# A change to a kernel

A Trainium2 kernel in raw Bass. Each change is traced through the code before it is run; then its result is given, and at the end why.

## The inputs

From the reference program:

~~~python
D_MODEL = 1024
BATCH = 1
SEQ = 512
DEPTH = 2
CHUNK = 64
Q_BLOCK = 128
N_A_LAYERS = DEPTH // 2
N_B_LAYERS = DEPTH - N_A_LAYERS
CONV_WIDTH = 31
D_FF = 4 * D_MODEL
N_HEADS = 8
QK_NOPE_DIM = 128
QK_ROPE_DIM = 64
QK_HEAD_DIM = QK_NOPE_DIM + QK_ROPE_DIM
V_HEAD_DIM = 128
Q_LORA_RANK = 384
KV_LORA_RANK = 256
ROPE_BASE = 10000.0
RMS_EPS = 1e-6
LN_EPS = 1e-5
DEPTH_2 = 1
DN_HEADS = 4
DN_HEAD_DIM = 128
DN_WIDTH = DN_HEADS * DN_HEAD_DIM
DN_QKV_WIDTH = 3 * DN_WIDTH
DN_CONV = 4
DN_CHUNK = 64
SWA_HEADS = 8
SWA_KV_HEADS = 2
SWA_HEAD_DIM = 64
SWA_GROUP = SWA_HEADS // SWA_KV_HEADS
SWA_WIDTH = SWA_HEADS * SWA_HEAD_DIM
SWA_KV_WIDTH = SWA_KV_HEADS * SWA_HEAD_DIM
WINDOW = 128
SWA_BLOCK = 128
REL_BUCKETS = 32
REL_MAX_DIST = 128
N_BRANCHES = 2
D_FF_2 = ((8 * D_MODEL // 3 + 255) // 256) * 256
D_IN = DN_QKV_WIDTH + DN_WIDTH + 2 * DN_HEADS + SWA_WIDTH + 2 * SWA_KV_WIDTH + N_BRANCHES * D_MODEL
EPS = 1e-6
_drawn_inputs = setup_inputs
def setup_inputs(seed=0):
    out = dict(first_inputs(seed))
    for name, value in second_inputs(seed + 1).items():
        if name != "x":
            out[name + "_2"] = value
    return out
def setup_inputs(seed=0):
    import zlib
    import numpy as np
    out = dict(_drawn_inputs(seed))
    spreads = {}
    factors = {'conv_b_pw1': 2.763,
     'conv_ln_b': 2.687,
     'mla_q_norm_g': 3.72,
     'attn_norm_2': 8.0,
     'dn_out_norm_2': 8.0,
     'swa_q_norm_2': 8.0,
     'swa_k_norm_2': 8.0,
     'swa_sinks_2': 200.0,
     'rel_bias_2': 23.291,
     'ffn_norm_2': 7.877}
    for name, (base, spread) in spreads.items():
        noise = np.random.default_rng([zlib.crc32(name.encode()), seed]).standard_normal(out[name].shape)
        drawn = base * np.exp(spread * noise) if base else spread * noise
        out[name] = __import__('jax').numpy.asarray(drawn.astype(out[name].dtype))
    for name, factor in factors.items():
        out[name] = (out[name] * factor).astype(out[name].dtype)
    return out
~~~

## The kernel

This version passes the check below. Parts that the changes do not touch are left out, as marked.

~~~python
import math
from contextlib import ExitStack
import concourse.bass as bass
from concourse import mybir
from concourse.alu_op_type import AluOpType as ALU
F32 = mybir.dt.float32
F32R = mybir.dt.float32r
ACT = mybir.ActivationFunctionType
AX_X = mybir.AxisListType.X
P = 128
SEQ = 512
TT = SEQ // P
# ... lines 13 to 24 left out
DN_H, DN_TAPS, DN_CH = 4, 4, 64
SW_H, SW_D = 8, 64
# ... lines 27 to 53 left out
for _name, _n in (("mix_pre", 16), ("mix_post", 16), ("ffn_pre", 16), ("ffn_post", 16), ("b_pw1", 16),
                  ("b_dw", 8), ("ln_g", 8), ("ln_b", 8), ("b_pw2", 8), ("q_norm", 3), ("kv_in", 8),
                  ("kv_norm", 2), ("attn_norm", 8), ("dn_out", 1), ("ffn_norm", 8), ("swa_q", 1),
                  ("swa_k", 1), ("w_dw", 8 * TAPS), ("dn_conv", 12 * DN_TAPS)):
# ... lines 58 to 88 left out
for _name, _n in (("mix0_pre", 8), ("ln", 8), ("kv", 2), ("q", 3), ("heads", 8), ("attn2", 8), ("swa", 4), ("dn", 4)):
    SPLIT0[_name] = _a
    _a += _n
def runs(first, last, breaks=()):
# ... lines 93 to 100 left out
def build(nc, A, out):
    ctx = ExitStack()
    with ctx:
# ... lines 104 to 115 left out
        Y = sb("Y", [P, DT, SEQ])
        Z = sb("Z", [P, 16, SEQ])
        E = sb("E", [P, 6, SEQ])
        SQ = sb("SQ", [P, 2, SEQ])
# ... lines 120 to 124 left out
        ps = ctx.enter_context(nc.psum_tensor("ps", [P, 8, SEQ], F32))
# ... lines 126 to 136 left out
        def vec(name, i=0):
            return PV[:, VEC[name] + i:VEC[name] + i + 1]
        eps_rms, eps_ln = small[:, 0:1], small[:, 1:2]
        UW = SEQ + PAD
        U = Z[:, 0:9, :].rearrange("p a b -> p (a b)")[:, 0:DT * UW].rearrange("p (t n) -> p t n", n=UW)
        diag = [[Z[:, 9 + j, k * P:(k + 1) * P] for k in range(PE_TAPS)] for j in range(2)]
        last_diag = [Z[:, 11 + i // 4, i % 4 * P:(i % 4 + 1) * P] for i in range(LAST_TAPS)]
        pool_sum, TAP_BANK, ODD_BANK = (E[:, 0, :], E[:, 1, :]), (6, 7), (4, 5)
        product = [E[:, 2 + i % 4, :] for i in range(POOL_TAPS)]
        cos_t, sin_t, rotate = Z[:, 14, :], Z[:, 15, :], Z[:, 13, 0:P]
        V = Z[:, 8:16, :].rearrange("p (t a) n -> p t (a n)", t=TT)
        rope_raw = Z[:, 8:10, :]
        onehot = E[0:BUCKETS + 1, 0, 0:RELW]
        rel_rows = E[0:SW_H, 1, 0:RELW]
        bias = E[:, 0:4, :].rearrange("p a n -> p (a n)").rearrange("p (h n) -> p h n", n=2 * P)
        rel_scratch = nc.dram_tensor("rel_scratch", (SW_H, P, RELW), F32, kind="Internal")
        sv_tok = E[:, 4, :]
        SLOTS, UNIT0, STAT = 16, 32, 0
        UNIT_SCORE, UNIT_TURN, UNIT_OUT = (5, 4), 6, 7
        dn_square = (E[:, 5, :], RS[:, :])
        def slot_bank(s):
            return (2, 3, 1)[s % 3] if s < SLOTS - 1 else STAT
        def slot_chunk(s):
            return START["qkv"] + s // 2
        def unit_keys(u):
            return P if u % 4 == 0 else 2 * P
        def unit_halves(t, u):
            return t.rearrange("p (h n) -> p h n", n=2 * P)[:, :, 0:unit_keys(u)]
        def unit_col(name, u, h=0, n=1):
            return small[:, COLS[name][0] + (2 * u + h) % 8:COLS[name][0] + (2 * u + h) % 8 + n]
        soft_sum, cum_exp = ps[:, STAT, 64:80], ps[:, STAT, 128:144]
        def by_head(t):
            return t.rearrange("p (h n) -> p h n", n=P)
        spread, row_exp, a_mat, a_turn = E[:, 0, :], E[:, 1, :], E[:, 2, :], Y[:, 5, :]
        level_mask = E[:, 0, :]
        qk, kbe = (E[:, 3, :], E[:, 4, :]), E[:, 5, :]
        state, v_new, turn_mask, junk = Y[:, 4, :], Y[:, 2, :], SQ[:, 0, :], SQ[:, 1, :]
        state_w = (by_head(NT[:, 0, :]), by_head(Y[:, 0, :]))
        state_q = (by_head(NT[:, 1, :]), by_head(Y[:, 1, :]))
        swap = K[:, DN_CH:DN_CH + P]
        def own_rows(n):
            return slice(n % 2 * DN_CH, (n % 2 + 1) * DN_CH)
        def other_rows(n):
            return own_rows(n + 1)
        def tile_cols(t):
            return slice(t * P, (t + 1) * P)
        def out_tile(t):
            return Z[:, 0:DN_H, tile_cols(t)]
        def k_rev(t):
            return Z[:, DN_H:2 * DN_H, tile_cols(t)]
        def vb_u(t):
            return Z[:, 2 * DN_H:3 * DN_H, tile_cols(t)]
        inverse = (Y[:, 6, :], Y[:, 7, :])
        HALF = SEQ // 2
        TOK = (slice(0, HALF), slice(HALF, SEQ))
        sq_half = SQ[:, :, :].rearrange("p a (h n) -> p (a h) n", n=HALF)
        presum, PRE_SUMS = NT[:, 0, :], (6, 4, 6, 6, 6)
        LATENT_BANK = 6
        POST = (ps[:, 4, 0:HALF], ps[:, 5, 0:HALF])
        ROWS, KK, KQ, K_TOK, V_TOK, A_TURN, W_BANK, U_BANK = 5, 2, 3, 0, 1, 5, 0, 1
        LEVEL_P, LEVEL_QR = (0, 1), (2, 3)
        WS, STATE, OUT_TURN = 4, 5, 4
        SIDE_GATE, SIDE_TERM = 6, 7
        branch_scratch = nc.dram_tensor("branch_scratch", (DT, P, SEQ), F32, kind="Internal")
        branch_pair = [E[:, 0:2, :], E[:, 2:4, :], E[:, 4:6, :], Y[:, 6:8, :]]
        def bcast_heads(m):
            return m.unsqueeze(1).to_broadcast([P, DN_H, P])
        raw_loaded = [sem("raw_loaded_even"), sem("raw_loaded_odd")]
        hi_ready, lo_ready, chunk_done = sem("hi_ready"), sem("lo_ready"), sem("chunk_done")
        pair_free = [sem("pair_free_even"), sem("pair_free_odd")]
        ones_loaded, vecs_loaded, onehot_loaded = sem("ones_loaded"), sem("vecs_loaded"), sem("onehot_loaded")
# ... lines 208 to 216 left out
        root_ready, root_read = sem("root_ready"), sem("root_read")
# ... lines 218 to 231 left out
        scores_ready, max_ready, probs_ready, probs_scaled, probs_turned, probs_back, pv_done = map(
            sem, ("scores_ready", "max_ready", "probs_ready", "probs_scaled", "probs_turned", "probs_back",
                  "pv_done"))
# ... lines 235 to 254 left out
        def tap(k, j, h=0):
            if isinstance(h, int):
                return vec("w_dw", k * DT + 2 * h + j)
# ... lines 258 to 271 left out
        def post_gain(i):
            name, at = (("mix_post", 0), ("ffn_post", 0), ("mix_post", DT), ("ffn_post", DT))[i]
            return lambda j: vec(name, at + j)
# ... lines 275 to 281 left out
        def rs_pair(tok=slice(0, SEQ)):
# ... lines 283 to 408 left out
        def _(act):
            steps = [0]
            def step(ins):
                steps[0] += 1
                ins.then_inc(act_step, 1)
                act.wait_ge(act_step, steps[0])
# ... lines 415 to 423 left out
            def square(stage, src, j=0):
# ... lines 425 to 427 left out
                act.activation(SQ[:, at % 2, :], src, ACT.Square).then_inc(squares_ready, 1)
            def root(stage, n_feat, eps):
                sums, rt = STAT_BANKS[stage]
                act.wait_ge(squares_summed, SQUARES0[stage] + SQUARES[stage])
                if READS_BEFORE[stage]:
                    act.wait_ge(root_read, READS_BEFORE[stage])
                step(act.activation(ps[:, rt, :], ps[:, sums, :], ACT.Ln, scale=1.0 / n_feat, bias=eps))
                act.activation(ps[:, rt, :], ps[:, rt, :], ACT.Exp, scale=-0.5).then_inc(root_ready, 1)
# ... lines 436 to 440 left out
            def split_heads(name, dst, n=8, j0=0):
                for j in range(j0, j0 + n):
                    act.wait_ge(root_read, READS0[name] + j + 1)
# ... lines 444 to 446 left out
            def boundary(i):
# ... lines 448 to 456 left out
                def post_root_of(half):
                    act.wait_ge(post_summed, 2 * i + half + 1)
                    step(act.activation(POST[half], POST[half], ACT.Ln, scale=1.0 / D, bias=eps_rms))
                    act.activation(POST[half], POST[half], ACT.Exp, scale=-0.5).then_inc(post_root, 1)
                def high(s, j, half):
                    (name, at, hi, _), hi_sem, _, _ = pre_norms(i)[s]
                    act.wait_ge(resid_half, DT * i + DT // 2 * half + j // 2 + 1)
                    act.activation(hi[:, j, TOK[half]], resid[:, j, TOK[half]], ACT.Copy,
                                   scale=vec(name, at + j)).then_inc(hi_sem, 1)
# ... lines 466 to 470 left out
                for m in range(2):
# ... lines 472 to 476 left out
                    for n in range(2):
                        act.activation(SQ[:, n, :], Y[:, 2 * m + n, :], ACT.Square).then_inc(post_sq, 1)
# ... lines 479 to 505 left out
            def pre_root_of(i):
                act.wait_ge(pre_summed, i + 1)
                sums = ps[:, PRE_SUMS[i], :]
                step(act.activation(sums, sums, ACT.Ln, scale=1.0 / D, bias=eps_rms))
# ... lines 510 to 518 left out
            def first_weights(c, half):
                w = slice(half * CW // 2, (half + 1) * CW // 2)
# ... lines 521 to 541 left out
            def sigmoid(j, h=0):
                multiplied(act, c0 + j, h)
                bias_ = (vec("b_pw1", DT + 2 * h + j) if isinstance(h, int) else
                         PV[:, bass.ds(h * 2 + (VEC["b_pw1"] + DT + j), 1)])
                act.activation(SQ[:, j % 2, :], ps[:, 2 * (j % 2) + 1, :], ACT.Sigmoid,
# ... lines 547 to 574 left out
            for j in range(2):
                tap_weights(j, DT // 2 - 1)
                if j:
                    act.wait_ge(shift_summed, 1)
                    step(act.activation(ps[:, SHIFT, :], ps[:, SHIFT, :], ACT.Copy, scale=1.0 / (SHIFT_TILES * P)))
# ... lines 580 to 593 left out
            step(act.activation(ps[:, ROOT, :], ps[:, SUMS, :], ACT.Ln, bias=eps_ln))
            act.activation(ps[:, ROOT, :], ps[:, ROOT, :], ACT.Exp, scale=-0.5).then_inc(root_ready, 1)
            base = SPLIT0["ln"]
            for j in range(DT):
                act.wait_ge(root_read, READS0["ln"] + j + 1)
                if j >= 2:
                    act.wait_ge(split_done, base + j - 1)
                step(act.activation(NT[:, (base + j) % 2, :], Y[:, j, :], ACT.Silu,
                                    scale=vec("ln_g", j), bias=vec("ln_b", j)))
# ... lines 603 to 658 left out
            for m in range(6):
                copy_pair(START["uq"] + m, (SQ[:, :, :], rope_raw)[m] if m < 2 else Y[:, 2 * m - 4:2 * m - 2, :])
# ... lines 661 to 672 left out
            def attend(n_keys, scale, group, dst):
                def back(it):
# ... lines 675 to 678 left out
                    act.activation(SQ[:, it % 2, 0:nk], ps[:, TURN[it % 2], 0:nk], ACT.Copy).then_inc(probs_back, 1)
# ... lines 680 to 708 left out
            root("swa_k0", SW_D, eps_rms)
            root("swa_q0", SW_D, eps_rms)
# ... lines 711 to 713 left out
            root("swa_k1", SW_D, eps_rms)
            root("swa_q1", SW_D, eps_rms)
# ... lines 716 to 721 left out
            def beta_and_softplus():
                step(act.activation(cols("beta"), cols("beta"), ACT.Exp, scale=-1.0))
                step(act.activation(cols("beta"), cols("beta"), ACT.Ln, bias=1.0))
                act.activation(cols("beta"), cols("beta"), ACT.Exp, scale=-1.0).then_inc(ba_ready, 1)
                step(act.activation(cols("soft"), cols("dt_in"), ACT.Abs))
                step(act.activation(cols("soft"), cols("soft"), ACT.Exp, scale=-1.0))
# ... lines 728 to 744 left out
            def unit_back(u):
# ... lines 746 to 748 left out
                act.activation(unit_halves(SQ[:, u % 2, :], u), unit_halves(ps[:, UNIT_TURN, :], u),
# ... lines 750 to 761 left out
            def dn_root_of(i):
                act.wait_ge(dn_summed, i + 1)
                sums = ps[:, STAT, :]
                step(act.activation(sums, sums, ACT.Ln, bias=eps_rms))
# ... lines 766 to 771 left out
            root("swa_q2", SW_D, eps_rms)
            head(START["qkv"] + 1)
            act.wait_ge(rows_loaded, 64)
            root("swa_q3", SW_D, eps_rms)
# ... lines 776 to 804 left out
            def copy_out(n):
                r = other_rows(n)
                act.wait_ge(o_ready, n + 1)
                act.activation(out_tile(n // 2)[r], by_head(ps[r, WS, :]), ACT.Copy).then_inc(o_copied, 1)
            def norm_out(t):
                act.wait_ge(o_copied, 2 * t + 2)
                for h in range(DN_H):
                    ins = act.activation(junk[:, h * P:(h + 1) * P], out_tile(t)[:, h, :], ACT.Square,
                                         accum_out=col("ba", DN_H * t + h))
                step(ins)
                sums = cols("ba")[:, DN_H * t:DN_H * (t + 1)]
                step(act.activation(sums, sums, ACT.Ln, scale=1.0 / P, bias=eps_rms))
                step(act.activation(sums, sums, ACT.Exp, scale=-0.5))
# ... lines 818 to 821 left out
            def side_sigmoid(j):
                act.wait_ge(side_clamped, j + 1)
                step(act.activation(RS[:, :], RS[:, :], ACT.Exp, scale=-1.0))
                step(act.activation(RS[:, :], RS[:, :], ACT.Ln, bias=1.0))
                act.activation(RS[:, :], RS[:, :], ACT.Exp, scale=-1.0).then_inc(side_gated, 1)
            for t in range(TT):
                par = t % 2
                act.wait_ge(rows_summed, t + 1)
                c0 = COLS["state_decay"][0] + 8 * par
                act.activation(small[:, c0:c0 + 8], ps[:, ROWS, DN_CH - 1:SEQ:DN_CH], ACT.Exp)
# ... lines 832 to 835 left out
                act.activation(qk[par], qk[par], ACT.Exp).then_inc(decays_ready, 1)
                act.wait_ge(tokens_turned, t + 1)
                for h in range(DN_H):
                    k, hp = DN_H * t + h, slice(h * P, (h + 1) * P)
                    act.activation(kbe[:, hp], ps[:, K_TOK, hp], ACT.Copy, scale=col("beta_exp", k))
                    act.activation(k_rev(t)[:, h, :], ps[:, K_TOK, hp], ACT.Copy, scale=col("rev_exp", k))
                    ins = act.activation(vb_u(t)[:, h, :], ps[:, V_TOK, hp], ACT.Copy, scale=col("beta", k))
# ... lines 843 to 855 left out
                act.activation(state_w[par], by_head(ps[:, W_BANK, :]), ACT.Copy)
                act.activation(vb_u(t), by_head(ps[:, U_BANK, :]), ACT.Copy).then_inc(wu_copied, 1)
# ... lines 858 to 885 left out
            def out_boundary():
# ... lines 887 to 893 left out
                def high(j, half):
                    added(j // 2, half)
                    act.activation(hi[:, j, TOK[half]], resid[:, j, TOK[half]], ACT.Copy,
                                   scale=vec(name, at + j)).then_inc(hi_sem, 1)
# ... lines 898 to 900 left out
                for m in range(2):
                    head(last - 1 + m)
                    added(m, 0)
                    pre_square(m, slice(0, SEQ))
# ... lines 905 to 934 left out
        def _(dve):
            steps = [0]
            def step(ins):
                steps[0] += 1
                ins.then_inc(dve_step, 1)
                dve.wait_ge(dve_step, steps[0])
            def take_root(stage):
                dve.wait_ge(root_ready, STAGE_NO[stage] + 1)
            def norm_split(name, src, gain, hi, lo, n=8, between=None):
# ... lines 944 to 950 left out
                for j in range(n):
# ... lines 952 to 955 left out
                    dve.scalar_tensor_tensor(out=NT[:, (base + j) % 2, :], in0=src(j), scalar=gain(j),
                                             in1=ps[:, ROOT, :], op0=ALU.mult, op1=ALU.mult).then_inc(root_read, 1)
# ... lines 958 to 966 left out
            def boundary(i, full, evacuate):
# ... lines 968 to 982 left out
                def low(s, j, half):
                    (name, at, hi, lo), hi_sem, lo_sem, base = pre_norms(i)[s]
                    dve.wait_ge(hi_sem, base + DT * half + j + 1)
                    dve.scalar_tensor_tensor(out=lo[:, j, TOK[half]], in0=resid[:, j, TOK[half]], scalar=vec(name, at + j),
                                             in1=hi[:, j, TOK[half]], op0=ALU.mult,
                                             op1=ALU.subtract).then_inc(lo_sem, 1)
                for m in range(2):
# ... lines 990 to 994 left out
                    ins = dve.tensor_tensor(NT[:, m, :], SQ[:, 0, :], SQ[:, 1, :], ALU.add)
                    if m:
                        step(ins)
# ... lines 998 to 1002 left out
                for n in range(2):
                    ins = dve.tensor_tensor(presum[:, TOK[0]], presum[:, TOK[0]], sq_half[:, n, :], ALU.add)
                    if n == 0:
                        step(ins)
# ... lines 1007 to 1050 left out
                for half in range(2):
                    dve.wait_ge(pre_sq, DT * i + DT // 2 * (half + 1))
                    for n in (4, 2, 1):
                        ins = dve.tensor_tensor(Z[:, 0:n, TOK[half]], Z[:, 0:n, TOK[half]], Z[:, n:2 * n, TOK[half]],
                                                ALU.add)
                        if n > 1:
                            step(ins)
# ... lines 1058 to 1066 left out
            for m in range(1, DT // 2):
                dve.wait_ge(squares_ready, 2 * m + 2)
                step(dve.tensor_tensor(Y[:, 0:2, :], Y[:, 0:2, :], Y[:, 2 * m:2 * m + 2, :], ALU.add))
# ... lines 1070 to 1073 left out
            def between_splits(j):
                if j == 0:
                    first_weights_low(0, slice(0, CW // 2), lambda: dve.wait_ge(first_hi, 1), first_lo)
                if j == 3:
                    first_weights_low(0, slice(CW // 2, CW), lambda: dve.wait_ge(hi_ready, 1), lo_ready)
            norm_split("mix0_pre", lambda j: resid[:, j, :], lambda j: vec("mix_pre", j),
                       lambda j: xh[:, j, :], lambda j: xl[:, j, :], between=between_splits)
            first_weights_low(1, slice(0, CW), lambda: dve.wait_ge(hi_ready, 2), lo_ready)
            def gate(j, h=0):
                dve.wait_ge(gate_ready, h * 2 + (j + 1))
                at = j % 2
                if isinstance(h, int):
                    dst, bias_ = U[:, 2 * h + j:2 * h + j + 1, PAD:UW], vec("b_pw1", 2 * h + j)
                else:
                    dst, bias_ = U[:, bass.ds(h * 2 + j, 1), PAD:UW], PV[:, bass.ds(h * 2 + (VEC["b_pw1"] + j), 1)]
                dve.scalar_tensor_tensor(out=dst, in0=ps[:, 2 * at:2 * at + 1, :], scalar=bias_,
                                         in1=SQ[:, at:at + 1, :], op0=ALU.add, op1=ALU.mult).then_inc(pair_free[at], 1)
# ... lines 1091 to 1109 left out
            def tile_sum(j, h, done):
# ... lines 1111 to 1114 left out
                b_dw = vec("b_dw", t) if isinstance(h, int) else PV[:, bass.ds(h * 2 + (VEC["b_dw"] + j), 1)]
# ... lines 1116 to 1177 left out
            for j in range(DT + 1):
                if j < DT:
                    dve.wait_ge(centred, j + 1)
                    dve.tensor_tensor(Y[:, j, :], Y[:, j, :], ps[:, ROOT, :], ALU.mult).then_inc(root_read, 1)
# ... lines 1182 to 1189 left out
            def mix_boundary(i):
                def full(m):
                    c = LAST[i] - 3 + m
                    if i == MIX0:
                        for n in range(2):
                            ins = dve.tensor_scalar(Y[:, 2 * m + n, :], ps[:, pair(c) + n, :], vec("b_pw2", 2 * m + n),
# ... lines 1196 to 1198 left out
                def half_of(m, half):
                    c = LAST[i] - 3 + m
                    if i == MIX0:
                        for n in range(2):
                            ins = dve.tensor_scalar(Y[:, 2 * m + n, TOK[half]], half_bank(c, half)[:, n, :],
                                                    vec("b_pw2", 2 * m + n), None, ALU.add)
# ... lines 1205 to 1265 left out
            norm_split("kv", lambda j: E[:, j, :], lambda j: vec("kv_norm", j), lambda j: xh[:, j, :],
                       lambda j: xl[:, j, :], 2)
            normed_pair(START["latent"] + 2, E[:, 4:6, :], LATENT_BANK)
            norm_split("q", lambda j: E[:, 3 + j, :], lambda j: vec("q_norm", j), lambda j: xh[:, 2 + j, :],
# ... lines 1270 to 1273 left out
            step(dve.memset(E[:, 4:6, :], 0.0))
            def rope(r, src, dsts):
                dve.wait_ge(rotated, r + 1)
                step(dve.tensor_tensor(NT[:, 0, :], ps[:, 6 + r % 2, :], sin_t, ALU.mult))
                step(dve.tensor_tensor(NT[:, 1, :], src, cos_t, ALU.mult))
                for n, (dst, p) in enumerate(dsts):
                    ins = dve.tensor_tensor(dst, NT[p, 0, :], NT[p, 1, :], ALU.add)
                    if n < len(dsts) - 1:
                        step(ins)
                ins.then_inc(roped, 1)
                dve.wait_ge(roped, r + 1)
            rope(0, E[:, 2, :], [(E[0:ROPE, 4, :], slice(0, ROPE)), (E[ROPE:P, 5, :], slice(ROPE, P))])
            for r in range(4):
                rope(r + 1, SQ[:, r, :] if r < 2 else rope_raw[:, r - 2, :], [(E[:, r, :], slice(0, P))])
            def attend(n_keys, group, name):
# ... lines 1289 to 1296 left out
                for it in range(34):
# ... lines 1298 to 1301 left out
                    if now:
                        dve.wait_ge(scores_ready, it + 1)
                        masked = marked(dve.memset(ps[0:DN_CH, bank, nk - DN_CH:nk], -BIG))
# ... lines 1305 to 1312 left out
                        dve.wait_ge(dve_step, largest)
                        dve.tensor_scalar(col("neg_max", k), col("max", k), -(QKD ** -0.5), None,
                                          ALU.mult).then_inc(max_ready, 1)
                    if before:
                        dve.wait_ge(dve_step, inverted)
                        if it >= 4:
                            dve.wait_ge(probs_turned, it - 3)
                        nb = n_keys(it - 2)
                        dve.tensor_scalar(NT[:, it % 2, 0:nb], ps[:, SCORE[(it - 2) % 4], 0:nb], col("row_sum", kb),
                                          None, ALU.mult).then_inc(probs_scaled, 1)
                    if it - 4 >= group and (it - 4) % group == 0:
                        output((it - 4) // group - 1)
                output(32 // group - 1)
            attend(lambda n: (n % 4 + 1) * P, 4, "heads")
            mix_boundary(MIX1)
            ffn(1)
            dve.wait_ge(pre_root, FFN1 + 1)
            normed_halves(START["sk"], Y[:, 4:8:2, :])
            normed_halves(START["sq"], Y[:, 0:2, :])
            norm_split("attn2", lambda j: resid[:, j, :], lambda j: vec("attn_norm", j),
                       lambda j: xh[:, j, :], lambda j: xl[:, j, :],
                       between=lambda j: normed_pair(START["sq"] + 1, Y[:, 2:4, :]) if j == 7 else None)
            def by_tile(name):
                return cols(name).rearrange("p (t n) -> p t n", n=DN_H)
            def all_tiles(name):
                return cols(name).unsqueeze(1).to_broadcast([P, TT, DN_H])
            def query_norm(i):
                take_root(f"swa_q{i}")
                dve.scalar_tensor_tensor(out=Y[:, i, :], in0=Y[:, i, :], scalar=vec("swa_q"),
                                         in1=ps[:, STAT_BANKS[f"swa_q{i}"][1], :],
                                         op0=ALU.mult, op1=ALU.mult).then_inc(root_read, 1)
# ... lines 1344 to 1356 stand in the diff
                dve.wait_ge(scores_ready, UNIT0 + u + 1)
                step(dve.scalar_tensor_tensor(out=scores, in0=scores, scalar=SW_D ** -0.5,
                                              in1=bias[:, 2 * j:2 * j + 2, 2 * P - unit_keys(u):2 * P],
                                              op0=ALU.mult, op1=ALU.add))
                step(dve.reduce_max(unit_col("max", u, 0, 2), scores, AX_X))
                for h in range(2):
                    ins = dve.tensor_scalar(unit_col("neg_max", u, h), unit_col("max", u, h),
                                            col("sinks", 2 * j + h), -1.0, ALU.max, ALU.mult)
                ins.then_inc(max_ready, 1)
            def unit_finish(u):
                dve.wait_ge(probs_ready, UNIT0 + u + 1)
                for h in range(2):
                    ins = dve.tensor_scalar(unit_col("row_sum", u, h), unit_col("row_sum", u, h),
                                            unit_col("sink_exp", u, h), None, ALU.add)
                step(ins)
                step(dve.reciprocal(unit_col("row_sum", u, 0, 2), unit_col("row_sum", u, 0, 2)))
                if u >= 2:
                    dve.wait_ge(probs_turned, UNIT0 + u - 1)
                dve.tensor_tensor(unit_halves(NT[:, u % 2, :], u), unit_halves(ps[:, UNIT_SCORE[u % 2], :], u),
                                  unit_col("row_sum", u, 0, 2).unsqueeze(2).to_broadcast([P, 2, unit_keys(u)]),
                                  ALU.mult).then_inc(probs_scaled, 1)
            def unit_low(j):
                dve.wait_ge(split_hi, SPLIT0["swa"] + j + 1)
                dve.tensor_tensor(hl[:, 4 + j, :], ps[:, UNIT_OUT, :], hh[:, 4 + j, :],
                                  ALU.subtract).then_inc(split_done, 1)
            def dn_tap(s, back):
                c = slot_chunk(s)
                w = vec("dn_conv", 12 * (DN_TAPS - 1 - back) + s)
                src, dst = ps[:, slot_bank(s), 0:SEQ - back], Z[:, s, back:SEQ]
                if back:
                    dve.wait_ge(dn_taps_done, 3 * s + back)
# ... lines 1388 to 1414 left out
            unit_begin(1)
            for s in range(1, SLOTS):
                if s == 1:
                    unit_finish(0)
                if s <= 12:
                    dn_tap(s - 1, 0)
                unit_finish(s)
                if s <= 12:
                    for back in range(1, DN_TAPS):
                        dn_tap(s - 1, back)
                if s == 1:
                    dve.wait_ge(softplus_out, 1)
                    step(dve.scalar_tensor_tensor(out=soft_sum, in0=cols("dt_in"), scalar=0.0, in1=soft_sum,
                                                  op0=ALU.max, op1=ALU.add))
                    dve.scalar_tensor_tensor(out=by_tile("decay"), in0=soft_sum.rearrange("p (t n) -> p t n", n=DN_H),
                                             scalar=-1.0, in1=all_tiles("a_exp"), op0=ALU.mult,
                                             op1=ALU.mult).then_inc(decay_ready, 1)
                if 4 <= s < 12:
                    dn_norm(s - 4)
                if s % 4 == 0:
                    unit_low(s // 4 - 1)
                if s + 1 < SLOTS:
                    unit_begin(s + 1)
                if s == 2:
                    dve.wait_ge(decay_exps, 1)
                    dve.tensor_tensor(cols("beta_exp"), cum_exp, cols("beta"), ALU.mult).then_inc(beta_exp_ready, 1)
            def spread_decay(t):
                k0 = COLS["decay"][0] + DN_H * t
                dve.tensor_copy(by_head(spread), small[:, k0:k0 + DN_H].unsqueeze(2)
                                .to_broadcast([P, DN_H, P])).then_inc(spread_ready, 1)
            spread_decay(0)
            unit_low(3)
            dve.wait_ge(consts_loaded, 16)
            dve.wait_ge(dn_normed, 2 * DN_H)
            step(dve.memset(state, 0.0))
            ident_h = bcast_heads(ident)
            def new_values(n):
                r = own_rows(n)
                dve.wait_ge(ws_ready, n + 1)
                dve.tensor_tensor(by_head(v_new[r, :]), vb_u(n // 2)[r], by_head(ps[r, WS, :]),
                                  ALU.subtract).then_inc(new_ready, 1)
            def new_state(n):
                dve.wait_ge(sum_ready, n + 1)
                for h in range(DN_H):
                    hp = slice(h * P, (h + 1) * P)
                    ins = dve.scalar_tensor_tensor(out=state[:, hp], in0=state[:, hp],
                                                   scalar=col("state_decay", n // 2 % 2 * 8 + 2 * h + n % 2),
                                                   in1=ps[:, STATE, hp], op0=ALU.mult, op1=ALU.add)
                ins.then_inc(state_ready, 1)
            def decayed_queries(t):
                dve.scalar_tensor_tensor(out=state_q[t % 2], in0=out_tile(t),
                                         scalar=float(P) ** -0.5, in1=by_head(row_exp), op0=ALU.mult,
                                         op1=ALU.mult).then_inc(qe_ready, 1)
            def halves(t):
                return t.rearrange("p (h n) -> p h n", n=P)
            def clamp_gate(j):
                dve.wait_ge(side_gate, j + 1)
                if j:
                    dve.wait_ge(branch_stored, 16 * j)
                dve.tensor_scalar(RS[:, :], ps[:, SIDE_GATE, :], -80.0, None, ALU.max).then_inc(side_clamped, 1)
            def branch_term(j):
                c = START["side"] + j
                multiplied(dve, c)
                dve.wait_ge(side_gated, j + 1)
                dve.tensor_tensor(RS[:, :], ps[:, SIDE_TERM, :], RS[:, :], ALU.mult).then_inc(pair_free[c % 2], 1)
            for t in range(TT):
                par = t % 2
                tok = slice(t * P, (t + 1) * P)
                if t:
                    spread_decay(t)
                    branch_term(2 * t - 1)
                dve.wait_ge(row_exp_ready, t + 1)
                for h in range(DN_H):
                    hp = slice(h * P, (h + 1) * P)
                    dve.scalar_tensor_tensor(out=a_mat[:, hp], in0=ps[:, ROWS, hp], scalar=col("cum", DN_H * t + h),
                                             in1=const("decay_mask"), op0=ALU.subtract, op1=ALU.add)
                    ins = dve.scalar_tensor_tensor(out=qk[par][:, hp], in0=ps[:, ROWS, hp],
# ... lines 1492 to 1498 left out
                for h in range(DN_H):
                    hp = slice(h * P, (h + 1) * P)
# ... lines 1501 to 1503 left out
                dve.scalar_tensor_tensor(out=qk[par], in0=ps[:, KQ, :], scalar=float(P) ** -0.5, in1=qk[par],
# ... lines 1505 to 1508 left out
                step(dve.tensor_tensor(by_head(level_mask), by_head(a_mat), bcast_heads(const("inv_mask")[:, 0:P]),
# ... lines 1510 to 1514 left out
                step(dve.tensor_tensor(by_head(turn_mask), by_head(ps[:, A_TURN, :]), bcast_heads(const("first_mask_t")),
                                       ALU.mult))
                dve.tensor_tensor(Y[:, 6:8, HALF:SEQ].rearrange("p g (h n) -> p g h n", n=P),
                                  ident.unsqueeze(1).unsqueeze(1).to_broadcast([P, 2, 2, P]),
                                  turn_mask.rearrange("p (g h n) -> p g h n", g=2, n=P), ALU.subtract).then_inc(level_t, 2)
# ... lines 1520 to 1522 left out
                for lv in range(1, 6):
                    mask = const("inv_mask")[:, lv * P:(lv + 1) * P].unsqueeze(1).to_broadcast([P, 2, P])
                    for g in range(2):
                        hs = slice(g * HALF, (g + 1) * HALF)
# ... lines 1527 to 1531 left out
                    for g in range(2):
                        dve.wait_ge(level_qr, 10 * t + 2 * lv + g - 1)
                        part = slice(0 if lv < 5 else HALF, SEQ)
# ... lines 1535 to 1552 left out
            for i in range(DN_H):
                dve.wait_ge(out_turned, i + 1)
                o = ps[:, OUT_TURN + i, :]
                dve.scalar_tensor_tensor(out=o, in0=o, scalar=vec("dn_out"), in1=Z[:, 12 + i, :], op0=ALU.mult,
# ... lines 1557 to 1560 left out
            for m in range(4):
# ... lines 1562 to 1565 left out
                step(dve.tensor_tensor(term, term, Z[:, 4 + 2 * m:6 + 2 * m, :], ALU.mult))
# ... lines 1567 to 1575 left out
            def out_boundary():
# ... lines 1577 to 1587 left out
                def low(j, half):
                    dve.wait_ge(hi_sem, base + DT * half + j + 1)
                    dve.scalar_tensor_tensor(out=lo[:, j, TOK[half]], in0=resid[:, j, TOK[half]], scalar=vec(name, at + j),
# ... lines 1591 to 1605 left out
                for half in range(2):
                    dve.wait_ge(pre_sq, DT * OUT + 4 + 2 * half)
                    for n in (4, 2, 1):
                        ins = dve.tensor_tensor(Z[:, 0:n, TOK[half]], Z[:, 0:n, TOK[half]], Z[:, n:2 * n, TOK[half]],
                                                ALU.add)
                        if n > 1:
                            step(ins)
# ... lines 1613 to 1631 left out
        def _(pe):
            def stats(stage, weights=ones, tiles=None):
# ... lines 1634 to 1637 left out
                for j in tiles:
                    pe.wait_ge(squares_ready, base + j + 1)
                    pe.matmul(ps[:, STAT_BANKS[stage][0], :], weights, SQ[:, (base + j) % 2, :], start=j == 0,
# ... lines 1641 to 1647 left out
            def project(c, hi, lo, h=0, k_tiles=DT, k0=0, need=None, second=None, second_need=None,
# ... lines 1649 to 1655 left out
                for n, k in order:
# ... lines 1657 to 1666 left out
                    w = slice(k * 2 * P + n * P, k * 2 * P + (n + 1) * P)
# ... lines 1668 to 1671 left out
            def project_half(c, half, hi, lo, need=None, second=None, second_need=None, midway=None):
# ... lines 1673 to 1677 left out
                for n, k in order:
# ... lines 1679 to 1686 left out
                    w = slice(k * 2 * P + n * P, k * 2 * P + (n + 1) * P)
# ... lines 1688 to 1783 left out
            def rest_square(j):
                at = SQUARES0["ln"] + j
                pe.wait_ge(squares_ready, at + 1)
                pe.matmul(ps[:, SUMS, :], ones, SQ[:, at % 2, :], start=j == 0, stop=j == DT - 1).then_inc(squares_summed, 1)
# ... lines 1788 to 1825 left out
            def turn_rope(r):
# ... lines 1827 to 1832 left out
                pe.matmul(ps[:, 6 + (r + 1) % 2, :], rotate, SQ[:, r, :] if r < 2 else rope_raw[:, r - 2, :],
# ... lines 1834 to 1852 left out
            pe.wait_ge(root_read, READS0["q"] + 3)
            def attend(n_keys, group, name, score, values):
# ... lines 1855 to 1866 left out
                def times_values(it):
                    blocks = n_keys(it) // P
# ... lines 1869 to 1871 left out
                        pe.wait_ge(split_done, SPLIT0[name] + g - 1)
                    dst, lhs = values(it, ps[:, OUTPUT[g % 2], :])
                    for j in range(blocks):
                        ins = pe.matmul(dst, lhs(j), SQ[:, it % 2, j * P:(j + 1) * P], start=j == 0,
                                        stop=j == blocks - 1)
                    ins.then_inc(pv_done, 1)
                for it in range(3):
                    scores(it)
                for it in range(32):
                    if it + 3 < 32:
                        scores(it + 3)
                    turn(it)
                    if it > 0:
                        times_values(it - 1)
                times_values(31)
            def mla_score(n, bank):
                h, i = n // 4, n % 4
                q, nk = slice(i * P, (i + 1) * P), (i + 1) * P
                pe.matmul(bank[:, 0:nk], Y[:, h, q], Z[:, h, 0:nk], start=True, stop=False)
                return pe.matmul(bank[:, 0:nk], E[:, h // 2, q], E[:, 4 + h % 2, 0:nk], start=False, stop=True)
            attend(lambda n: (n % 4 + 1) * P, 4, "heads", mla_score,
                   lambda n, bank: (bank[:, (n % 4) * P:(n % 4 + 1) * P],
                                    lambda j: V[:, j, (n // 4) * P:(n // 4 + 1) * P]))
            project(START["wo"], hh, hl, need=operand("heads"), paired=False)
            project(START["wo"] + 1, hh, hl)
            boundary(MIX1, hh, hl)
            ffn(1)
            def unit_scores(u):
                j, i = u // 4, u % 4
                if u >= 2:
# ... lines 1902 to 1909 stand in the diff
                if u:
                    pe.wait_ge(probs_back, UNIT0 + u)
                for h in range(2):
                    for b in range(unit_keys(u) // P):
                        at = slice((2 * h + b) * P, (2 * h + b + 1) * P)
                        ins = pe.transpose(ps[:, UNIT_TURN, at], NT[:, u % 2, at], ident)
                ins.then_inc(probs_turned, 1)
            def unit_values(u):
                j, i, blocks = u // 4, u % 4, unit_keys(u) // P
# ... lines 1919 to 1926 stand in the diff
                                        start=b == 0, stop=b == blocks - 1)
                ins.then_inc(pv_done, 1)
            def dn_stat(i):
                pe.wait_ge(dn_sq, i + 1)
                if i:
                    pe.wait_ge(dn_normed, i)
                else:
                    pe.wait_ge(beta_exp_ready, 1)
                pe.matmul(ps[:, STAT, :], ones, dn_square[i % 2], start=True, stop=True).then_inc(dn_summed, 1)
            def decay_sums():
                pe.wait_ge(decay_ready, 1)
                pe.matmul(ps[:, STAT, 0:16], const("tri"), cols("decay"), start=True, stop=True)
                pe.matmul(ps[:, STAT, 16:32], const("rev"), cols("decay"), start=True, stop=True).then_inc(decay_summed, 1)
            heads = [(h, slice(h * P, (h + 1) * P)) for h in range(DN_H)]
            def rows(t):
                pe.wait_ge(spread_ready, t + 1)
                if t == 0:
                    pe.wait_ge(probs_scaled, UNIT0 + SLOTS - 1)
                if t:
                    pe.wait_ge(at_ready, t)
                if t > 1:
                    pe.wait_ge(state_ready, 2 * t - 2)
                for h, hp in heads:
                    ins = pe.matmul(ps[:, ROWS, hp], spread[:, hp], const("tri"), start=True, stop=True)
                ins.then_inc(rows_summed, 1)
            def slot(s, hooks):
                c, n = slot_chunk(s), s % 2
                if n == 0:
                    pe.wait_ge(lo_ready, c + 1)
                was = s - 3
                if s == 0:
# ... lines 1958 to 1967 left out
                for m in range(3 * DT):
# ... lines 1969 to 1971 left out
                    w = slice((m // 3 * 2 + n) * P, (m // 3 * 2 + n + 1) * P)
# ... lines 1973 to 1981 left out
            def first_scores():
                pe.wait_ge(root_read, READS0["swa_q1"] + 1)
                unit_scores(0)
            def first_turn():
                pe.wait_ge(root_read, READS0["swa_q3"] + 1)
# ... lines 1987 to 2014 left out
                    j, r = i // 36, i % 36
                    c, p = START["side"] + j, (START["side"] + j) % 2
                    if r < 24:
                        if r == 0:
                            pe.wait_ge(lo_ready, c + 1)
                            if j:
                                pe.wait_ge(side_clamped, j)
                        k, w0, bank, last, k0 = r // 3, 0, SIDE_GATE, 23, 0
                        hi, lo = xh, xl
                    else:
                        if r == 24 and j:
                            emptied(pe, c - 1)
                        if r == 24 and j == 0:
                            pe.wait_ge(split_done, SPLIT0["swa"] + 4)
                        k, w0, bank, last, k0 = r // 3 - 8, 1024, SIDE_TERM, 35, 4
                        hi, lo = hh, hl
                    wt, xt = passes(hi, lo, whi, wlo)[r % 3]
                    ins = pe.matmul(ps[:, bank, :], wt[:, p, w0 + k * P:w0 + (k + 1) * P], xt[:, k0 + k, :],
                                    start=r in (0, 24), stop=r == last)
                    if r == 23:
                        ins.then_inc(side_gate, 1)
                    if r == 35:
                        ins.then_inc(chunk_done, 1)
                side_at[0] += n
            def with_state(n):
                e, par = n % 2, n // 2 % 2
                if e == 0:
                    pe.wait_ge(wu_copied, n // 2 + 1)
                    pe.wait_ge(qe_ready, n // 2 + 1)
                if n:
# ... lines 2045 to 2056 stand in the diff
                    pe.wait_ge(qk_ready, t + 1)
                    if n:
                        pe.wait_ge(row_exp_ready, min(t + 2, TT))
                else:
                    pe.wait_ge(at_ready, min((n + 3) // 2, TT))
                pe.wait_ge(new_ready, n + 1)
                for h, hp in heads:
                    ins = pe.matmul(ps[:, STATE, hp], k_rev(t)[r, h, :], v_new[r, hp], start=True, stop=True)
                ins.then_inc(sum_ready, 1)
                for h, hp in heads:
                    cs = slice(h * P + n % 2 * DN_CH, h * P + (n % 2 + 1) * DN_CH)
                    ins = pe.matmul(ps[other_rows(n), WS, hp], qk[t % 2][r, cs], v_new[r, hp], start=False,
                                    stop=h == DN_H - 1)
                ins.then_inc(o_ready, 1)
            for t in range(TT):
                par = t % 2
                tok = slice(t * P, (t + 1) * P)
                if t:
                    rows(t)
                    with_state(2 * t - 2)
                    pe.wait_ge(level_t, 12 * t)
                for h, hp in heads:
                    pe.matmul(ps[:, KK, hp], Z[:, DN_H + h, tok], Z[:, DN_H + h, tok], start=True, stop=True)
                for h, hp in heads:
                    ins = pe.matmul(ps[:, KQ, hp], Z[:, DN_H + h, tok], Z[:, h, tok], start=True, stop=True)
                ins.then_inc(products_ready, 1)
                if t == 0:
                    emptied(pe, START["z"] + 1)
                    pe.wait_ge(dn_silu_ready, 6)
                for h, hp in heads:
                    pe.transpose(ps[:, K_TOK, hp], Z[:, DN_H + h, tok], ident)
                for h, hp in heads:
                    ins = pe.transpose(ps[:, V_TOK, hp], Z[:, 2 * DN_H + h, tok], ident)
                ins.then_inc(tokens_turned, 1)
                side(6)
                if t:
                    chunk_out(2 * t - 2)
                side(6)
                pe.wait_ge(a_ready, t + 1)
                if t:
                    pe.wait_ge(state_ready, 2 * t - 1)
                for h, hp in heads:
                    ins = pe.transpose(ps[:, A_TURN, hp], a_mat[:, hp], ident)
                ins.then_inc(a_turned, 1)
                if t:
                    with_state(2 * t - 1)
# ... lines 2103 to 2106 left out
                for lv in range(1, 6):
# ... lines 2108 to 2111 left out
                    for g in range(2):
                        pe.wait_ge(level_t, 12 * t + 2 * lv + g - 1)
                        for i in range(2):
                            hp = slice((2 * g + i) * P, (2 * g + i + 1) * P)
                            ip = slice(i * P, (i + 1) * P)
# ... lines 2117 to 2120 left out
                    for g in range(2):
                        pe.wait_ge(level_m, 10 * t + 2 * lv + g - 1)
                        for i in range(2):
                            hp = slice((2 * g + i) * P, (2 * g + i + 1) * P)
                            ip, up = slice(i * P, (i + 1) * P), slice(HALF + i * P, HALF + (i + 1) * P)
                            if lv < 5:
                                pe.matmul(ps[:, LEVEL_QR[g], ip], inverse[g][:, up], level_mask[:, hp],
                                          start=True, stop=True)
                            ins = pe.matmul(ps[:, LEVEL_QR[g], up], level_mask[:, hp], inverse[g][:, up],
# ... lines 2130 to 2132 left out
                for h, hp in heads:
                    if h % 2 == 0:
                        pe.wait_ge(level_t, 12 * t + 11 + h // 2)
                    up = slice(HALF + h % 2 * P, HALF + (h % 2 + 1) * P)
                    pe.matmul(ps[:, W_BANK, hp], kbe[:, hp], inverse[h // 2][:, up], start=True, stop=True)
                    ins = pe.matmul(ps[:, U_BANK, hp], inverse[h // 2][:, up], vb_u(t)[:, h, :], start=True, stop=True)
# ... lines 2139 to 2175 left out
def pack(inputs):
# ... lines 2177 to 2245 left out
    for name, v in (("swa_q", "swa_q_norm_2"), ("swa_k", "swa_k_norm_2")):
        for i in range(2):
            vecs[i * SW_D:(i + 1) * SW_D, VEC[name]] = a[v][0]
# ... lines 2249 to 2252 left out
    same = i // DN_CH == j // DN_CH
# ... lines 2254 to 2256 left out
    const("half_ones", i // SW_D == j // SW_D)
# ... lines 2258 to 2298 left out
~~~

## The check

Each version is built for the chip and then run in the instruction-level simulator with its race detector on. The run must end, and the outputs must be finite and agree with the reference within bounds. A version can fail by a data race, a semaphore race, a deadlock, NaN or inf, wrong values, a read of memory that it has not written, or a refusal by the build. The simulator fills memory that was never written with NaN and refuses most reads of bytes that still belong to an earlier tile. The race detector takes semaphore waits and drains, with what follows from them, as order. Queue order serves between TensorE's matmuls and transposes, except in the row-tile case below; on another engine it does not order a compute instruction's write after an earlier compute instruction's read, whatever the distance. It also counts as data races, when nothing orders them, two engines on one PSUM bank and 32-partition quadrant, reads included; two matmuls from different row tiles of one tiling mode into one bank and quadrant; and two Pool instructions in which different Q7 cores both read or both write the same 16 partitions, the cores being counted from each operand's start partition. A wait on an engine's compute instruction covers its earlier compute instructions. Most reads of SBUF or PSUM bytes last written under another tensor's name are refused, padding included.

## Change 1, to the kernel above

~~~diff
--- before.py
+++ after.py
@@ -1344,13 +1344,9 @@
             def key_norm(i):
                 take_root(f"swa_k{i}")
                 rt = STAT_BANKS[f"swa_k{i}"][1]
-                up, down = Y[:, 4 + 2 * i, :], Y[:, 5 + 2 * i, :]
-                dve.memset(down[0:SW_D, :], 0.0)
-                step(dve.scalar_tensor_tensor(out=down[SW_D:P, :], in0=up[SW_D:P, :], scalar=vec("swa_k")[SW_D:P, :],
-                                              in1=ps[SW_D:P, rt, :], op0=ALU.mult, op1=ALU.mult))
-                step(dve.scalar_tensor_tensor(out=up[0:SW_D, :], in0=up[0:SW_D, :], scalar=vec("swa_k")[0:SW_D, :],
-                                              in1=ps[0:SW_D, rt, :], op0=ALU.mult, op1=ALU.mult))
-                dve.memset(up[SW_D:P, :], 0.0).then_inc(root_read, 1)
+                keys = Y[:, 4 + 2 * i, :]
+                dve.scalar_tensor_tensor(out=keys, in0=keys, scalar=vec("swa_k"), in1=ps[:, rt, :], op0=ALU.mult,
+                                         op1=ALU.mult).then_inc(root_read, 1)
             def unit_begin(u):
                 j = u // 4
                 scores = unit_halves(ps[:, UNIT_SCORE[u % 2], :], u)
@@ -1902,8 +1898,9 @@
                     pe.wait_ge(probs_scaled, UNIT0 + u - 1)
                 keys = slice(max(i - 1, 0) * P, (i + 1) * P)
                 for h in range(2):
+                    r = slice(h * SW_D, (h + 1) * SW_D)
                     ins = pe.matmul(ps[:, UNIT_SCORE[u % 2], h * 2 * P:h * 2 * P + unit_keys(u)],
-                                    Y[:, j, i * P:(i + 1) * P], Y[:, 4 + 2 * (j // 2) + h, keys], start=True, stop=True)
+                                    Y[r, j, i * P:(i + 1) * P], Y[r, 4 + 2 * (j // 2), keys], start=True, stop=True)
                 ins.then_inc(scores_ready, 1)
             def unit_turn(u):
                 pe.wait_ge(probs_scaled, UNIT0 + u + 1)
@@ -1919,8 +1916,8 @@
                 pe.wait_ge(probs_back, UNIT0 + u + 1)
                 if i == 0 and j:
                     pe.wait_ge(split_done, SPLIT0["swa"] + j)
-                for h in range(2):
-                    for b in range(blocks):
+                for b in range(blocks):
+                    for h in range(2):
                         v0 = (max(i - 1, 0) + b) * P + j // 2 * SW_D
                         ins = pe.matmul(ps[h * SW_D:(h + 1) * SW_D, UNIT_OUT, i * P:(i + 1) * P],
                                         sv_tok[:, v0:v0 + SW_D], SQ[:, u % 2, (2 * h + b) * P:(2 * h + b + 1) * P],
@@ -2045,12 +2042,11 @@
                     pe.wait_ge(state_ready, n)
                     pe.wait_ge(o_copied, n)
                 for h, hp in heads:
+                    pe.matmul(ps[other_rows(n), WS, hp], state_q[par][:, h, e * DN_CH:(e + 1) * DN_CH],
+                              state[:, hp], start=h == 0, stop=False)
                     ins = pe.matmul(ps[own_rows(n), WS, hp], state_w[par][:, h, e * DN_CH:(e + 1) * DN_CH],
                                     state[:, hp], start=True, stop=True)
                 ins.then_inc(ws_ready, 1)
-                for h, hp in heads:
-                    pe.matmul(ps[other_rows(n), WS, hp], state_q[par][:, h, e * DN_CH:(e + 1) * DN_CH],
-                              state[:, hp], start=h == 0, stop=False)
             def chunk_out(n):
                 r, t = own_rows(n), n // 2
                 if n % 2 == 0:
~~~

### Trace

1. The diff, hunk by hunk.
- Hunk 1, `key_norm` on VectorE: four instructions become one over all 128 partitions of `Y[:, 4 + 2 * i, :]`; `Y[:, 5]` and `Y[:, 7]` are no longer written here. Semaphores `root_read`, `dve_step`.
- Hunk 2, `unit_scores` on TensorE: both operands are cut to partitions `r`, 64 at a time; the moving operand is `Y[r, 4 + 2 * (j // 2), keys]` for both `h`. Banks `UNIT_SCORE = (5, 4)`, semaphore `scores_ready`.
- Hunk 3, `unit_values`: the `h` and `b` loops swap. Bank `UNIT_OUT = 7`, operands `sv_tok`, `SQ`, semaphore `pv_done`.
- Hunk 4, `with_state`: the `state_q` matmuls move into the loop of the `state_w` matmuls. Bank `WS = 4`, semaphore `ws_ready`.

2. Hunk 1, values. The old code left normed keys in `up[0:64]` and `down[64:128]`, both computed from `up`, with zeros in the other halves. The new instruction computes `keys * swa_k * root` on partitions 0 to 127 in place, the union of the two. `pack` fills `vecs[i * SW_D:(i + 1) * SW_D, VEC[name]]` for `i` in 0 and 1, so the scalar is written on all 128 partitions. The old code read `ps[SW_D:P, rt]` and `ps[0:SW_D, rt]`; the new read `ps[:, rt, :]` covers the same bytes behind `take_root`. `Y[:, 4:8:2, :]` is the destination of `normed_halves(START["sk"], ...)`, slots 4 and 6, exactly the slots read for `i = 0, 1`.

3. Hunk 1, legality and counts. One SBUF tensor input, one PSUM tensor input and an SBUF pointer scalar, all starting at partition 0: the same operand form as `query_norm`, with a single PSUM tensor input. `root_read` still rises once per call, now on the instruction that reads the root and writes the keys, so counts such as `READS0["swa_q1"] + 1` keep their meaning. Two `step` calls per call vanish; `steps[0]` is a running counter, so later `dve_step` thresholds shrink together with the increments.

4. Hunk 1, what leaves with the removed block. The two waits on `dve_step` go. Did they order anything beyond the block? They ordered the second write after the read of `up[64:128]` and the memset after both; those accesses are gone. They also drained earlier VectorE work; the lines that call `key_norm` are left out, so neighbours cannot be checked. Does anything read slots 5 and 7 unwritten? `unit_scores` no longer reads them; `a_turn = Y[:, 5]` and `inverse[1] = Y[:, 7]` are later names, partly in omitted lines. They also held earlier data: the `uq` copies write `Y[:, 2 * m - 4:2 * m - 2]` for `m = 2..5`, slots 0 to 7.

5. Hunk 2, values. Before, head `h` contracted 128 partitions of the query against a key slot whose other half was zero. Now it contracts only partitions `64h` to `64h + 63`. The sums are equal: for `u = 0`, `j = 0`, `h = 0` uses `Y[0:64, 0, 0:128]` and `Y[0:64, 4, 0:128]`; `h = 1` uses `Y[64:128, 0, 0:128]` and `Y[64:128, 4, 0:128]`. For `u = 9`, `j = 2`, `i = 1`, slot 6, keys 0:256. For `u = 15`, `j = 3`, `i = 3`, slot 6, keys 256:512. Both operands of each matmul start on the same partition, 0 or 64, a legal tile row.

6. Hunk 2, placement. Which tiles and banks do the two matmuls use? The Trainium skill, "TensorE: Matmul & The Clock Gate", states that the tile's row follows the start partition of the operands and that matmuls in distinct row groups run concurrently. So `h = 0` is a 64-row tile at row 0 and `h = 1` a 64-row tile at row 64, each with 128 output partitions, one tiling mode. Outputs:
- `u = 0`: bank 5, columns 0:128 and 256:384, partitions 0 to 127.
- `u = 1`: bank 4, columns 0:256 and 256:512.
- `u = 9`: bank 4, the same columns.
- `u = 15`: bank 4, the same columns.
Both matmuls of a unit write all four quadrants of one bank.

7. Hunk 2, order. Is there any wait between the two? The loop body holds only `r = slice(...)` and `pe.matmul`. The wait `probs_scaled >= UNIT0 + u - 1` stands before the loop and only for `u >= 2`; `scores_ready` rises after the loop, on the second matmul. Between them is queue order alone, which the check does not accept across row tiles. The Trainium skill, "PSUM — Partial Sum Buffer", states that different row tiles cannot use one bank at the same time, that software must synchronise them, and that disjoint columns of a bank and quadrant still collide. Before the change both matmuls were full 128-row ones, ordered by the queue. Now `first_scores` calls `unit_scores(0)` and issues two unordered writes from row tiles 0 and 64 into bank 5: a data race, repeated in all 16 units.

8. Hunk 3. For `u = 1`, `blocks = 2`, the order is (b0,h0), (b0,h1), (b1,h0), (b1,h1). `h = 0` writes partitions 0:64 and `h = 1` partitions 64:128 of bank 7, columns 128:256. Does `start=b == 0` of `h = 1` clear the bits of the open group of `h = 0`? A starting matmul clears only the quadrants it writes, here 2 and 3, so quadrants 0 and 1 keep their bits and (b1,h0) accumulates. For `u = 0`, `blocks = 1`, the order is unchanged; for `u = 15`, columns 384:512, the same pattern as `u = 1`. Operands span 128 partitions, so these are column tiles on disjoint quadrants. `pv_done` sits on (b1,h1), still the last matmul issued, and matmuls complete in program order.

9. Hunk 4. For `n = 0`, own rows are 0:64 and other rows 64:128; for `n = 1` they swap; `n = 7` matches `n = 1`. The `state_q` group starts only at `h == 0` on the other rows; the `state_w` starts clear the own quadrants only, so the bits that `chunk_out` accumulates onto with `start=False` remain set. The moved matmuls stay behind `qe_ready`, `state_ready >= n` and `o_copied >= n`, the last covering `copy_out(n - 1)`, which reads bank 4. `ws_ready` is on the last `state_w` matmul and now covers the `state_q` writes too. `new_values(n)` reads `ps[own_rows(n), WS]` after it. Both kinds contract 128 rows, so queue order holds between them.

10. Weighing. Hunks 1, 3 and 4 keep values and order as far as the printed lines go; the dropped drains of step 4 are only a possible, unverified concern. The operands are legal, so a build refusal is unlikely. Step 7 holds on every schedule and is met at `unit_scores(0)`, before hunks 3 and 4 run. The forecast is a data race on PSUM bank 5 between the two row-tile score matmuls.

Verdict before the run: it fails with a data race (chance of passing: 4 in 100).

### Result

The version failed with a data race.

~~~text
PsumBankConflict: PSUM bank conflict (core 0): PE WRITE(ps) and the earlier PE WRITE(ps) both use PSUM bank 5, partitions 0-31, and nothing orders them: the earlier instruction is PE instruction #5589 and engine PE is only synchronized with PE instructions through #5577. PSUM collision: two Tensor Engine matmuls from different row tiles (stationary operands at SBUF partitions 0 and 64, tiling mode 64x128) write the same PSUM bank quadrant (partitions 0-127 and 0-127) without ordering. The PE array runs different row tiles of one tiling mode concurrently; on trn2 this is NRT error 1004 (PSUM_COLLISION) at 4 or more fp32 columns per matmul and silently wrong sums at 1-2 columns.
Prior Instruction I-11975 :  PE Matmult wait:S[root_read]>=33 out=[dt.float32@ps_set+2560:[[4096, 128], [1, 128]]] in=[dt.float32@Y_set+2048:[[4096, 64], [1, 128]], dt.float32@Y_set:[[4096, 64], [1, 128]]] start_tensor_calc=True stop_tensor_calc=True tile_size=(64, 128) tile_position=(0, 0) 
Current Instruction I-11976 :  PE Matmult out=[dt.float32@ps_set+2816:[[4096, 128], [1, 128]]] in=[dt.float32@Y_set+264192:[[4096, 64], [1, 128]], dt.float32@Y_set+262144:[[4096, 64], [1, 128]]] start_tensor_calc=True stop_tensor_calc=True tile_size=(64, 128) tile_position=(64, 0)  update:S[scores_ready]++1
~~~

## Trying a fix

Step 7 found this: I-11975 (tile position 0) and I-11976 (position 64), the two matmuls of `unit_scores(0)`, write bank 5 with PE synchronized only through #5577. A repair needs a completion wait between them in every unit; the row split itself can stay.

~~~diff
--- before.py
+++ after.py
@@ -216,4 +216,5 @@
         squares_ready, squares_summed = sem("squares_ready"), sem("squares_summed")
         root_ready, root_read = sem("root_ready"), sem("root_read")
+        score_half = sem("score_half")
         split_hi, split_done = sem("split_hi"), sem("split_done")
         first_hi, first_lo, squares_added = sem("first_hi"), sem("first_lo"), sem("squares_added")
@@ -1902,4 +1903,7 @@
                     ins = pe.matmul(ps[:, UNIT_SCORE[u % 2], h * 2 * P:h * 2 * P + unit_keys(u)],
                                     Y[r, j, i * P:(i + 1) * P], Y[r, 4 + 2 * (j // 2), keys], start=True, stop=True)
+                    if h == 0:
+                        ins.then_inc(score_half, 1)
+                        pe.wait_ge(score_half, u + 1)
                 ins.then_inc(scores_ready, 1)
             def unit_turn(u):
~~~

The first matmul of unit `u` raises `score_half` to `u + 1`, and TensorE waits for that before the second, so the two row tiles are ordered. Reuse of the bank two units later stays behind `probs_scaled`. The wait needs units issued in order, as `scores_ready` already does. Remaining risks are one more semaphore and a fault hidden in the left-out callers of `key_norm` or in hunks 3 and 4; a pass is likely. Chance of passing: 84 in 100.

The patched version passed the check.

The pass confirms that the `score_half` wait orders the two row tiles, with all four hunks kept; no run tested a hunk alone, and the patched version was not run on a chip. It cures the fault and gives up the overlap of a unit's two score matmuls. "A repair needs a completion wait" is too strong: separate banks would also satisfy the rule.

## Why change 1 failed

The fault is in `unit_scores`, as step 7 has it. The rule comes from the check, the message and the Trainium skill, "PSUM — Partial Sum Buffer": different row tiles of one tiling mode may not write one bank and quadrant without synchronisation. The old lines used 128-partition operands, where queue order serves. On a chip, that page reports error 1004 at 4 or more fp32 columns; these write 128 or 256 (not run on a chip).

The trace in hindsight. Steps 6 and 7 decided it and hold. Step 4's doubt over the dropped `dve_step` waits rested on left-out lines, the callers of `key_norm`; the patched version keeps those waits out and passes, so the check found no harm in it. Steps 5, 8 and 9 had not been run to the end when the first fault stopped the run. The patched version keeps all four hunks and passes, which agrees with those steps taken together, though no hunk was run alone. No second fault showed.

To carry over. When a change slices matmul operands to a partition range that starts at different rows (0 and 64), list the PSUM bank and quadrants each such matmul writes. Two row tiles of one tiling mode into one bank and quadrant need a semaphore wait or an explicit drain between them, or separate banks, even at disjoint columns; the check also accepts separate quadrants.
